# A change to a kernel

A Trainium2 kernel in Tile for eight cores. Each change is traced through the code before it is run; then its result is given, and at the end why.

## The inputs

From the reference program:

~~~python
D_MODEL = 1024
BATCH = 1
SEQ = 1024
DEPTH = 1
D_MIX = D_MODEL
D_A = D_MIX // 2
D_B = D_MIX - D_A
N_HEADS_A = 4
HEAD_DIM_A = D_A // N_HEADS_A
CHUNK = 128
N_GROUPS_B = 4
GROUP_DIM_B = D_B // N_GROUPS_B
D_IN = 3 * D_A + 2 * D_B
EPS = 1e-6
kernel_name = "hybrid_gmlp_fnet_encoder_layer"
_first_inputs = setup_float32
_narrow_inputs = setup_float32
_drawn_inputs = setup_float32
def setup_float32(seed: int = 0) -> dict:
    key = jax.random.key(0)
    ks = jax.random.split(key, 16)
    f32 = jnp.float32
    x = jax.random.normal(ks[0], (BATCH, SEQ, D_MODEL), f32)
    pre_g = 1.0 + 0.02 * jax.random.normal(ks[1], (DEPTH, D_MODEL), f32)
    post_g = 1.0 + 0.02 * jax.random.normal(ks[2], (DEPTH, D_MODEL), f32)
    w_in = jax.random.normal(ks[3], (DEPTH, D_MODEL, D_IN), f32) * D_MODEL ** -0.5
    ln_g = 1.0 + 0.02 * jax.random.normal(ks[4], (DEPTH, D_A), f32)
    ln_b = 0.02 * jax.random.normal(ks[5], (DEPTH, D_A), f32)
    w_s = jax.random.normal(ks[6], (DEPTH, N_HEADS_A, CHUNK, CHUNK), f32) * CHUNK ** -0.5
    b_s = 0.02 * jax.random.normal(ks[7], (DEPTH, N_HEADS_A, CHUNK), f32)
    w_f = jax.random.normal(ks[8], (DEPTH, N_GROUPS_B, GROUP_DIM_B, GROUP_DIM_B), f32) * GROUP_DIM_B ** -0.5
    b_f = 0.02 * jax.random.normal(ks[9], (DEPTH, N_GROUPS_B, GROUP_DIM_B), f32)
    w_out = jax.random.normal(ks[10], (DEPTH, D_MIX, D_MODEL), f32) * D_MIX ** -0.5
    return {"x": x, "pre_g": pre_g, "post_g": post_g, "w_in": w_in,
            "ln_g": ln_g, "ln_b": ln_b, "w_s": w_s, "b_s": b_s,
            "w_f": w_f, "b_f": b_f, "w_out": w_out}
def setup_float32(seed=0):
    import zlib
    import numpy as np
    out = dict(_first_inputs(seed))
    spreads = {}
    factors = {}
    for name, (base, spread) in spreads.items():
        noise = np.random.default_rng([zlib.crc32(name.encode()), seed]).standard_normal(out[name].shape)
        drawn = base * np.exp(spread * noise) if base else spread * noise
        out[name] = __import__('jax').numpy.asarray(drawn.astype(out[name].dtype))
    for name, factor in factors.items():
        out[name] = (out[name] * factor).astype(out[name].dtype)
    return out
def setup_float32(seed=0):
    out = dict(_narrow_inputs(seed))
    wider = {'post_g': 4.42, 'ln_g': 7.21, 'ln_b': 6.11, 'b_s': 6.78, 'b_f': 4.28}
    for name, times in wider.items():
        mean = out[name].mean()
        out[name] = (mean + times * (out[name] - mean)).astype(out[name].dtype)
    return out
def setup_float32(seed=0):
    import zlib
    import numpy as np
    out = dict(_drawn_inputs(seed))
    spreads = {}
    factors = {}
    for name, (base, spread) in spreads.items():
        noise = np.random.default_rng([zlib.crc32(name.encode()), seed]).standard_normal(out[name].shape)
        drawn = base * np.exp(spread * noise) if base else spread * noise
        out[name] = __import__('jax').numpy.asarray(drawn.astype(out[name].dtype))
    for name, factor in factors.items():
        out[name] = (out[name] * factor).astype(out[name].dtype)
    return out
def setup_inputs():
    return {k: jnp.asarray(v).astype(jnp.bfloat16) for k, v in setup_float32(0).items()}
~~~

## The kernel

This version passes the check below.

~~~python
import numpy as np
import ml_dtypes
import concourse.bass as bass
from concourse import mybir
from concourse.libnrt import PhysicalAddress, get_dma_mask_from_physical, logical_to_physical_core_id
BF = mybir.dt.bfloat16
F32 = mybir.dt.float32
ACT = mybir.ActivationFunctionType
ALU = mybir.AluOpType
ENG = mybir.EngineType
EPS = 1e-6
N = 1024
GROUP = [list(range(8))]
ARMS = 512
def input_shard_spec():
    half = (None, "core_a", None, None)
    return {
        "w_s": half,
        "w_f": half,
        "b_s": (None, "core_a", None),
        "b_f": (None, "core_a", None),
        "ln_g": (None, "core_a"),
        "ln_b": (None, "core_a"),
    }
def _tables():
    n = np.arange(N)
    seq = np.zeros((8, 128, 4, 258))
    low = np.zeros((8, 8, 258))
    for r in range(8):
        k = 128 * r + np.arange(129)
        ang = 2 * np.pi * ((n[:, None] * k[None, :]) % N) / N
        both = np.concatenate([np.cos(ang), np.sin(ang)], axis=1)
        for d in range(4):
            q = r ^ d
            seq[r, 1:, d] = both[q * 128 + 1:q * 128 + 128]
            low[r, d * 2] = (both[q * 128] + both[(7 - q) * 128]) / 2
            low[r, d * 2 + 1] = (both[q * 128] - both[(7 - q) * 128]) / 2
    d = np.arange(128)
    a2 = 2 * np.pi * ((d[:, None] * d[None, :]) % 128) / 128
    k = 1.0 / np.sqrt(N * 128.0)
    chan = np.concatenate([np.cos(a2) * k, -np.sin(a2) * k, np.eye(128)], axis=1)
    bf = ml_dtypes.bfloat16
    return seq.reshape(8 * 128, 4 * 258).astype(bf), low.reshape(64, 258).astype(bf), chan.astype(bf)
PIECES = [
    (0, 2, 3, 1),
    (0, 4, 5, 1),
    (0, 6, 7, 1),
    (0, 1, 4, 2),
    (0, 5, 8, 2),
    (1, 1, 4, 1),
    (1, 4, 7, 2),
    (1, 5, 8, 2),
]
EARLY = (2, 4)
def _core(arm, rank):
    logical = arm.logical - arm.logical % 8 + rank
    phys = logical_to_physical_core_id(logical, arm.node_id_4, trn_type="TRN2")
    pa = PhysicalAddress.from_phys(phys, node_id=arm.node_id_4)
    return pa, get_dma_mask_from_physical(arm.pa.phys, phys)
def kernel(tc, ins, outs):
    nc = tc.nc
    out = outs[0]
    seq_np, low_np, chan_np = _tables()
    seq_d = nc.inline_tensor(seq_np, name="seq_dft")
    low_d = nc.inline_tensor(low_np, name="low_dft")
    chan_d = nc.inline_tensor(chan_np, name="chan_dft")
    x_d = ins["x"][0]
    w_in = ins["w_in"][0]
    w_out = ins["w_out"][0]
    with (
        tc.sbuf_pool(name="sb", bufs=1) as sb,
        tc.psum_pool(name="ps", bufs=1) as ps,
    ):
        def S(shape, dt, name):
            return sb.tile(shape, dt, name=name)
        zall = S([128, 4, 512], BF, "zall")
        zlow = S([128, 256], BF, "zlow")
        nc.vector.memset(zlow[:], 0.0)
        stall = S([128, 2, 2, 6], F32, "stall")
        yrecv = S([128, N], BF, "yrecv")
        oall = S([128, 8, N], BF, "oall")
        with (
            tc.collective(
                replica_groups=GROUP,
                shared_outs=[zall[:], zlow[:], stall[:], yrecv[:], oall[:]],
                sems=14,
            ) as cc,
            tc.manual_schedule(engines={ENG.PE, ENG.Activation, ENG.DVE, ENG.SP, ENG.Pool}),
        ):
            _body(tc, ins, out, cc, S, ps, seq_d, low_d, chan_d, x_d, w_in, w_out, zall, zlow, stall, yrecv, oall)
def _body(tc, ins, out, cc, S, ps, seq_d, low_d, chan_d, x_d, w_in, w_out, zall, zlow, stall, yrecv, oall):
    nc = tc.nc
    z_sem, st_sem, done, y_sems, o_sems = cc.sems[0], cc.sems[1], cc.sems[2], cc.sems[3:6], cc.sems[6:14]
    def send(rank_of, dst, src, sem, split=None, block=False):
        for arm in tc.SwitchCoreId([ENG.Pool], n=ARMS):
            me = arm.logical % 8
            transfers = []
            used = 0
            for t, (target, d) in enumerate(rank_of(me)):
                pa, mask = _core(arm, target)
                if split:
                    mask &= split[t]
                used |= mask
                piece = src(d) if callable(src) else src
                transfers.append(
                    bass.RemoteDMATransfer(
                        dma_engine_mask=mask,
                        srcs=[piece],
                        dsts=[bass.Dst(dst(d), rid=pa.rid, pnc=pa.pnc, write_sem=sem.sem)],
                        alu_op=bass.HOSTGEN_ALU_COPY,
                    )
                )
            cc.remote_dma_fused(transfers, local_sem=done)
            cc.wait_inc(done, bin(used).count("1"), acquire_for_writing=[piece], block_collective=block)
    ident = S([128, 128], BF, "ident")
    chan = S([128, 256], BF, "chan")
    vecs = S([12, 128], BF, "vecs")
    x = S([128, 2, N], BF, "x")
    wz = S([128, 8, 256], BF, "wz")
    wvu = S([128, 8, 2, 256], BF, "wvu")
    wg = S([128, 8, 2, 256], BF, "wg")
    ws = S([128, 2, 128], BF, "ws")
    wf = S([128, 2, 128], BF, "wf")
    lnb = S([2, 256], BF, "lnb")
    rwb = S([2, 256], BF, "rwb")
    seq = S([128, 4, 258], BF, "seq")
    low = S([128, 258], BF, "low")
    wo = S([128, 4, N], BF, "wo")
    pog = S([128, N], BF, "pog")
    nc.scalar.dma_start(out=ident[:], in_=chan_d[:, 256:384])
    nc.scalar.dma_start(out=ws[:], in_=ins["w_s"][0].rearrange("h p q -> p h q"))
    nc.scalar.dma_start(out=vecs[0:8, :], in_=ins["pre_g"][0].rearrange("(j p) -> j p", p=128))
    nc.vector.memset(lnb[:], 1.0)
    nc.scalar.dma_start(out=lnb[0:1, :], in_=ins["ln_b"][0:1, :])
    nc.scalar.dma_start(out=rwb[1:2, :], in_=ins["b_s"].rearrange("l h p -> l (h p)"))
    one = S([128, 128], BF, "one")
    nc.gpsimd.memset(low[:], 0.0)
    mh = S([128, 2], F32, "mh")
    nc.vector.memset(mh[:], -0.5)
    nc.vector.memset(one[:], 1.0)
    junk = S([128, 2], BF, "junk")
    nc.scalar.activation(junk[:], mh[:], ACT.Gelu)
    sp_pid = nc.sync.partition_id()
    nc.sync.dma_start(out=x[:, 0, :], in_=x_d[bass.ds(896 - sp_pid * 128, 128), :])
    nc.sync.dma_start(out=x[:, 1, :], in_=x_d[bass.ds(sp_pid * 128, 128), :])
    sp_half = nc.sync.snap((sp_pid // 4) * 256)
    w4 = w_in.rearrange("(j p) (t e) -> p j t e", p=128, e=512)
    def load_w(dst, j, t):
        nc.sync.dma_start(out=dst, in_=w4[:, j:j + 4, t, bass.ds(sp_half, 256)])
    for j in (0, 4):
        load_w(wz[:, j:j + 4, :], j, 3)
    for j in (0, 4):
        load_w(wvu[:, j:j + 4, 1, :], j, 1)
        load_w(wvu[:, j:j + 4, 0, :], j, 0)
    for j in (0, 4):
        load_w(wg[:, j:j + 4, 0, :], j, 2)
        load_w(wg[:, j:j + 4, 1, :], j, 4)
    nc.sync.dma_start(out=vecs[8:10, :], in_=ins["ln_g"][0].rearrange("(j p) -> j p", p=128))
    nc.sync.dma_start(out=vecs[10:12, :], in_=ins["b_f"][0])
    nc.sync.dma_start(out=low[0:8, :], in_=low_d[bass.ds(sp_pid * 8, 8), :])
    def bank(name, k):
        return ps.tile([128, 512], F32, name=name, tag="proj%d" % k, bufs=1)
    def trbank(name):
        return ps.tile([128, 8, 128], BF, name=name, tag="tr", bufs=2)
    def ybank(c):
        return ps.tile([128, 512], F32, name="y_ps%d" % c, tag="y", bufs=2)
    sq = S([128, N], BF, "sq")
    ssx = S([128, 2], F32, "ssx")
    rst = S([128, 2], F32, "rst")
    hrst = S([128, 2], F32, "hrst")
    vt = S([128, 12], F32, "vt")
    hT = S([128, 2, 8, 128], BF, "hT")
    mirror = S([128, 128], BF, "mirror")
    zs = S([128, 2, 256], BF, "zs")
    warm = ybank(0)
    for _ in range(21):
        nc.tensor.matmul(warm[:, 0:128], one[:], one[:], start=True, stop=True)
    vt_ps = trbank("vt_ps")
    nc.tensor.transpose(vt_ps[:, 0, 0:8], vecs[0:8, :], ident[0:8, 0:8])
    nc.vector.tensor_copy(vt[:, 0:8], vt_ps[:, 0, 0:8])
    def square(i):
        nc.scalar.activation(sq[:], x[:, i, :], ACT.Square, scale=1.0 / 32, accum_out=ssx[:, i:i + 1])
    def x_half(i, j, tag, act=False):
        xt_ps = ps.tile([128, 8, 128], BF, name="xt_ps", tag=tag, bufs=2)
        for k in range(4):
            nc.tensor.transpose(xt_ps[:, k, :], x[:, i, (j + k) * 128:(j + k + 1) * 128], ident[:])
        if act:
            for k in range(j, j + 4):
                nc.scalar.activation(hT[:, i, k, :], xt_ps[:, k - j, :], ACT.Copy, scale=vt[:, k:k + 1])
        else:
            nc.vector.tensor_tensor(
                hT[:, i, j:j + 4, :], xt_ps[:, 0:4, :], vt[:, j:j + 4].unsqueeze(2).to_broadcast([128, 4, 128]), ALU.mult
            )
    wst = S([128, 2, 128], BF, "wst")
    mc = S([128, 3, 256], BF, "mc")
    tb = S([128, 256], BF, "tb")
    def const_wst():
        t = ps.tile([128, 8, 128], BF, name="wst_ps", tag="y", bufs=2)
        for h in range(2):
            nc.tensor.transpose(t[:, h, :], ws[:, h, :], ident[:])
        nc.vector.tensor_copy(wst[:], t[:, 0:2, :])
    def const_vt():
        p = trbank("vt2_ps")
        nc.tensor.transpose(p[:, 0, 0:12], vecs[:], ident[0:12, 0:12])
        nc.scalar.copy(vt[:, 8:12], p[:, 0, 8:12])
    def const_m():
        p = ybank(1)
        for i in range(2):
            nc.tensor.matmul(p[:, i * 256:(i + 1) * 256], chan[:, i * 128:(i + 1) * 128], wf[:].rearrange("p g e -> p (g e)"), start=True, stop=True)
        nc.scalar.copy(mc[:, 0:2, :].rearrange("p a b -> p (a b)"), p[:])
        nc.scalar.activation(mc[:, 2, :], p[:, 256:512], ACT.Copy, scale=-1.0)
    def const_rw():
        p = ybank(0)
        nc.tensor.matmul(p[0:1, 0:256], one[:, 0:1], wst[:].rearrange("p h q -> p (h q)"), start=True, stop=True)
        nc.scalar.copy(rwb[0:1, :], p[0:1, 0:256])
    def const_tb():
        p = ybank(1)
        for h in range(2):
            sl = slice(h * 128, h * 128 + 128)
            nc.tensor.matmul(p[:, sl], lnb[:, sl], rwb[:, sl], start=True, stop=True)
        return p
    z_ps = [bank("z_ps%d" % i, i) for i in range(2)]
    def z_half(i, j0):
        for j in range(j0, j0 + 4):
            nc.tensor.matmul(z_ps[i][:, 0:256], hT[:, i, j, :], wz[:, j, :], start=(j == 0), stop=(j == 7))
    nc.gpsimd.tensor_copy(mirror[:, 0:1], ident[:, 0:1])
    nc.gpsimd.tensor_copy(mirror[:, 1:128], ident[:, 127:0:-1])
    const_wst()
    for _ in range(4):
        nc.tensor.matmul(warm[:, 0:128], one[:], one[:], start=True, stop=True)
    square(0)
    x_half(0, 0, "tr")
    x_half(0, 4, "tr")
    const_rw()
    x_half(1, 4, "y", act=True)
    square(1)
    x_half(1, 0, "tr")
    tb_ps = const_tb()
    z_half(0, 0)
    nc.scalar.copy(tb[:], tb_ps[:, 0:256])
    nc.vector.tensor_scalar(rst[:], ssx[:], EPS, None, ALU.add)
    nc.gpsimd.tensor_tensor(rst[:], rst[:], mh[:], ALU.pow)
    z_half(0, 4)
    z_half(1, 0)
    z_half(1, 4)
    nc.vector.tensor_scalar(hrst[:], rst[:], 0.5, None, ALU.mult)
    for i in range(2):
        nc.scalar.activation(zs[:, i, :], z_ps[i][:, 0:256], ACT.Copy, scale=rst[:, i:i + 1])
    def fold():
        nc.tensor.matmul(z_ps[0][:, 256:512], mirror[:], zs[:, 0, :], start=True, stop=True)
        for t, op in enumerate((ALU.add, ALU.subtract)):
            nc.vector.tensor_tensor(zall[:, 0, t * 256:(t + 1) * 256], zs[:, 1, :], z_ps[0][:, 256:512], op)
        send(
            lambda me: [(me ^ d, d) for d in (1, 2, 3)],
            lambda d: zall[:, d, :],
            zall[:, 0, :],
            z_sem,
            split=[0x1F, 0x3E0, 0x7C00],
        )
        send(
            lambda me: [(me ^ d, d * 2 + t) for d in (1, 2, 3) for t in range(2)],
            lambda k: zlow[k:k + 1, :],
            lambda k: zall[0:1, 0, (k % 2) * 256:(k % 2) * 256 + 256],
            z_sem,
            split=[3 << 2 * k for k in range(6)],
        )
        cc.wait_inc(z_sem, 27, acquire=[zall[:, 1:4, :], zlow[2:8, :]])
        nc.gpsimd.memset(seq[0:1, 0, 0:1], 0.0)
        nc.sync.dma_start(out=zlow[0:2, :], in_=zall[0:1, 0, :].rearrange("o (t c) -> o t c", t=2))
        nc.sync.dma_start(out=seq[:].rearrange("p j k -> p (j k)"), in_=seq_d[bass.ds(sp_pid * 128, 128), :])
        nc.sync.dma_start(out=chan[:], in_=chan_d[:, 0:256])
        nc.sync.dma_start(out=wf[:], in_=ins["w_f"][0].rearrange("g c e -> c g e"))
    def load_wo(j):
        nc.sync.dma_start(out=wo[:, j:j + 2, :], in_=w_out[bass.ds(sp_half + j * 256, 256), :].rearrange("(j p) e -> p j e", p=128))
    vu = S([128, 2, 512], BF, "vu")
    mv = S([128, 2, 2], F32, "mv")
    vr = S([128, 2], F32, "vr")
    vn = S([128, 2, 256], BF, "vn")
    th = S([128, 2, 512], BF, "th")
    sig = S([128, 2, 512], BF, "sig")
    sg = S([128, 2, 512], BF, "sg")
    us = S([128, 2, 256], BF, "us")
    sgT = S([128, 2, 256], BF, "sgT")
    mx = S([128, 2, 256], BF, "mx")
    aT = S([128, 2, 256], BF, "aT")
    bT = S([128, 2, 256], BF, "bT")
    def proj(banks, w, i, j0):
        for j in range(j0, j0 + 4):
            nc.tensor.matmul(banks[i][:], hT[:, i, j, :], w[:, j].rearrange("p t e -> p (t e)"), start=(j == 0), stop=(j == 7))
    vps = [bank("vu_ps%d" % i, 2 + i) for i in range(2)]
    for e in (256, 0):
        for i in range(2):
            for j in range(4):
                nc.tensor.matmul(vps[i][:, e:e + 256], hT[:, i, j, :], wvu[:, j, e // 256, :], start=(e > 0 and j == 0), stop=False)
            if e == 0 and i == 0:
                fold()
    for i in range(2):
        proj(vps, wvu, i, 4)
        nc.scalar.activation(vu[:, i, :], vps[i][:], ACT.Gelu, scale=rst[:, i:i + 1])
        nc.vector.bn_stats(stall[:, i, 0, :], vu[:, i, 256:512])
    send(
        lambda me: [(7 - me, 0), (7 - me, 1)],
        lambda i: stall[:, 1 - i, 1, :],
        lambda i: stall[:, i, 0, :],
        st_sem,
        split=[0xFF, 0xFF00],
    )
    cc.wait_inc(st_sem, 8, acquire=[stall[:, :, 1, :]])
    nc.gpsimd.memset(wo[0:1, 0:3:2, 0:1], 0.0)
    load_wo(2)
    load_wo(0)
    nc.sync.dma_start(out=pog[:], in_=ins["post_g"][0:1, :].to_broadcast([128, N]))
    gps = [bank("g_ps0", 0), None]
    def act_gate(i):
        nc.scalar.activation(th[:, i, :], gps[i][:], ACT.Tanh, scale=hrst[:, i:i + 1])
    proj(gps, wg, 0, 0)
    for t in range(2):
        for j in range(4, 8):
            sl = slice(t * 256, t * 256 + 256)
            nc.tensor.matmul(gps[0][:, sl], hT[:, 0, j, :], wg[:, j, t, :], start=False, stop=(t == 1 and j == 7))
    act_gate(0)
    def norm_v():
        for k in range(2):
            nc.vector.bn_aggr(mv[:, k, :], stall[:, k].rearrange("p a b -> p (a b)"))
        nc.vector.tensor_scalar(vr[:], mv[:, :, 1], EPS, None, ALU.add)
        nc.gpsimd.tensor_tensor(vr[:], vr[:], mh[:], ALU.pow)
    def scale_v():
        for k in range(2):
            nc.vector.tensor_scalar(vn[:, k, :], vu[:, k, 256:512], mv[:, k, 0:1], vr[:, k:k + 1], ALU.subtract, ALU.mult)
    def gate(i):
        nc.vector.tensor_scalar(sig[:, i, :], th[:, i, :], 1.0, hrst[:, i:i + 1], ALU.add, ALU.mult)
        nc.vector.tensor_tensor(sg[:, i, :], sig[:, i, :], gps[i][:], ALU.mult)
    def gate_u(i):
        nc.vector.tensor_tensor(us[:, i, :], sg[:, i, 0:256], vu[:, i, 0:256], ALU.mult)
    def gate_tr(i, part):
        t = trbank("gt_ps")
        for h in range(2):
            a = us[:, i, h * 128:(h + 1) * 128] if part == 0 else sg[:, i, 256 + h * 128:384 + h * 128]
            nc.tensor.transpose(t[:, h, :], a, ident[:])
        t = t[:, 0:2, :].rearrange("p a b -> p (a b)")
        if part:
            nc.scalar.copy(sgT[:, i, :], t)
        return t
    uv = S([128, 2, 258], BF, "uv")
    def dft(g):
        p = bank("uv_ps", 0 if g else 3)
        for d in range(4):
            for t in range(2):
                sl = slice(t * 129, t * 129 + 129)
                lhs = zall[:, d, t * 256 + g * 128:t * 256 + g * 128 + 128]
                nc.tensor.matmul(p[:, sl], lhs, seq[:, d, sl], start=(d == 0 and t == 0), stop=False)
        nc.tensor.matmul(p[:, 0:258], zlow[:, g * 128:g * 128 + 128], low[:], start=False, stop=True)
        nc.scalar.copy(uv[:, g, :], p[:, 0:258])
    def mix(i, m):
        for h in range(2):
            nc.tensor.matmul(m[:, i * 256 + h * 128:i * 256 + h * 128 + 128], vn[:, i, h * 128:(h + 1) * 128], wst[:, h, :], start=True, stop=True)
    def chan_mix(i, p, g):
        if True:
            sl = slice(i * 256 + g * 128, i * 256 + g * 128 + 128)
            ml = slice(g * 128, g * 128 + 128)
            u = uv[:, g, 0:128] if i else uv[:, g, 128:0:-1]
            v = uv[:, g, 129:257] if i else uv[:, g, 257:129:-1]
            nc.tensor.matmul(p[:, sl], mc[:, 0, ml], u, start=True, stop=False)
            nc.tensor.matmul(p[:, sl], mc[:, 1 if i else 2, ml], v, start=False, stop=True)
    def mixed(i, m):
        for h in range(2):
            sl = slice(h * 128, h * 128 + 128)
            nc.vector.scalar_tensor_tensor(mx[:, i, sl], m[:, i * 256 + h * 128:i * 256 + h * 128 + 128], vt[:, 8 + h:9 + h], tb[:, sl], ALU.mult, ALU.add)
    def a_part(i, t):
        nc.vector.tensor_tensor(aT[:, i, :], mx[:, i, :], t, ALU.mult)
    def b_part(i, p):
        for g in range(2):
            sl = slice(g * 128, g * 128 + 128)
            nc.vector.scalar_tensor_tensor(bT[:, i, sl], p[:, i * 256 + g * 128:i * 256 + g * 128 + 128], vt[:, 10 + g:11 + g], sgT[:, i, sl], ALU.add, ALU.mult)
    def y_mm(i, y, sl, j, last):
        l = aT[:, i, j * 128:(j + 1) * 128] if j < 2 else bT[:, i, (j - 2) * 128:(j - 1) * 128]
        nc.tensor.matmul(y[:, 0:sl.stop - sl.start], l, wo[:, j, sl], start=(j == 2), stop=last)
    gh = [bank("g1_ps%d" % t, 1 + t) for t in range(2)]
    def g1_mm(j, t):
        nc.tensor.matmul(gh[t][:, 0:256], hT[:, 1, j, :], wg[:, j, t, :], start=(j == 0), stop=(j == 7))
    def g1_half(t):
        sl = slice(t * 256, t * 256 + 256)
        for j in range(4, 8):
            g1_mm(j, t)
        nc.scalar.activation(th[:, 1, sl], gh[t][:, 0:256], ACT.Tanh, scale=hrst[:, 1:2])
        nc.scalar.activation(sig[:, 1, sl], th[:, 1, sl], ACT.Identity, scale=hrst[:, 1:2], bias=hrst[:, 1:2])
    def gate1(t):
        sl = slice(t * 256, t * 256 + 256)
        nc.vector.tensor_tensor(sg[:, 1, sl], sig[:, 1, sl], gh[t][:, 0:256], ALU.mult)
    for j in range(4):
        for t in range(2):
            g1_mm(j, t)
    const_vt()
    const_m()
    gate(0)
    norm_v()
    gate_u(0)
    dft(0)
    gate_tr(0, 1)
    dft(1)
    tu = gate_tr(0, 0)
    scale_v()
    p0 = ybank(1)
    chan_mix(0, p0, 0)
    g1_half(1)
    chan_mix(0, p0, 1)
    b_part(0, p0)
    m = bank("mix_ps", 3)
    mix(0, m)
    mix(1, m)
    mixed(0, m)
    a_part(0, tu)
    g1_half(0)
    ysend = S([128, N], BF, "ysend")
    cols = [slice(0, 512), slice(512, 768), slice(768, 1024)]
    h = [slice(0, 512), slice(512, 1024)]
    y0 = [ybank(0), ybank(1)]
    def y_send(c):
        sl = cols[c]
        src = y0[0][:] if c == 0 else y0[1][:, sl.start - 512:sl.stop - 512]
        nc.scalar.copy(ysend[:, sl], src)
        send(lambda me: [(7 - me, 0)], lambda d: yrecv[:, sl], ysend[:, sl], y_sems[c], block=c == 2)
    p = bank("b_ps", 0)
    for j in (2, 3):
        y_mm(0, y0[0], h[0], j, False)
    for g in range(2):
        chan_mix(1, p, g)
    for j in (0, 1):
        y_mm(0, y0[0], h[0], j, j == 1)
    y_send(0)
    gate1(1)
    gate1(0)
    for j in (2, 3):
        y_mm(0, y0[1], h[1], j, False)
    gate_tr(1, 1)
    mixed(1, m)
    gate_u(1)
    b_part(1, p)
    for j in (0, 1):
        y_mm(0, y0[1], h[1], j, j == 1)
    tu = gate_tr(1, 0)
    y_send(1)
    y_send(2)
    a_part(1, tu)
    for c, sl in enumerate(cols):
        cc.wait_inc(y_sems[c], 8, acquire=[yrecv[:, sl]])
    ssy = S([128, 4], F32, "ssy")
    yr = S([128, 1], F32, "yr")
    yg = S([128, N], BF, "yg")
    yn = S([128, N], BF, "yn")
    o = S([128, N], BF, "o")
    y1 = [bank("y1_ps%d" % c, k) for c, k in enumerate((2, 1, 3))]
    pid = nc.partition_id(engines={ENG.SP, ENG.Activation})
    def receive(c):
        w = cols[c].stop - cols[c].start
        nc.tensor.matmul(y1[c][:, 0:w], ident[:], yrecv[:, cols[c]], start=False, stop=True)
        nc.scalar.activation(sq[:, cols[c]], y1[c][:, 0:w], ACT.Square, scale=1.0 / 32, accum_out=ssy[:, c:c + 1])
    def gain(c):
        nc.vector.tensor_tensor(yg[:, cols[c]], y1[c][:, 0:cols[c].stop - cols[c].start], pog[:, cols[c]], ALU.mult)
    for js in ((2, 3), (0, 1)):
        for c in range(3):
            for j in js:
                y_mm(1, y1[c], cols[c], j, False)
            if not js[0]:
                receive(c)
                if c == 0:
                    gain(0)
    nc.vector.tensor_tensor(ssy[:, 3:4], ssy[:, 0:1], ssy[:, 1:2], ALU.add)
    nc.vector.scalar_tensor_tensor(yr[:], ssy[:, 2:3], EPS, ssy[:, 3:4], ALU.add, ALU.add)
    nc.gpsimd.tensor_tensor(yr[:], yr[:], mh[:, 0:1], ALU.pow)
    gain(1)
    gain(2)
    nc.scalar.activation(yn[:, h[1]], yg[:, h[1]], ACT.Copy, scale=yr[:])
    for sl in (slice(0, 256), slice(256, 512)):
        nc.vector.scalar_tensor_tensor(o[:, sl], yg[:, sl], yr[:], x[:, 1, sl], ALU.mult, ALU.add)
    nc.vector.tensor_tensor(o[:, h[1]], yn[:, h[1]], x[:, 1, h[1]], ALU.add)
    rows = out[0].rearrange("(r p) e -> p r e", p=128)
    for arm in tc.SwitchCoreId([ENG.Pool], n=ARMS):
        me = arm.logical % 8
        if me:
            pa, mask = _core(arm, 0)
            parts = [slice(0, 256), slice(256, 512), h[1]] if me in EARLY else h
            for sl in parts:
                c = sl.start // 512
                sem = [s for s, (k, r0, r1, step) in zip(o_sems, PIECES) if k == c and me in range(r0, r1, step)][0]
                cc.remote_dma_fused(
                    [
                        bass.RemoteDMATransfer(
                            dma_engine_mask=mask,
                            srcs=[o[:, sl]],
                            dsts=[bass.Dst(oall[:, me, sl], rid=pa.rid, pnc=pa.pnc, write_sem=sem.sem)],
                            alu_op=bass.HOSTGEN_ALU_COPY,
                        )
                    ],
                    local_sem=done,
                )
                cc.wait_inc(done, bin(mask).count("1"), acquire_for_writing=[o[:, sl]], block_collective=sl is h[1])
        else:
            for sem, (c, r0, r1, step) in zip(o_sems, PIECES):
                inc = sum((16 if r < 4 else 8) * (2 if c == 0 and r in EARLY else 1) for r in range(r0, r1, step))
                cc.wait_inc(sem, inc, acquire=[oall[:, r, h[c]] for r in range(r0, r1, step)])
    with tc.If(pid == 0):
        nc.sync.dma_start(out=out[0, 0:128, :], in_=o[:])
        for c, r0, r1, step in PIECES:
            eng = nc.sync if r0 % 2 else nc.scalar
            eng.dma_start(out=rows[:, r0:r1:step, h[c]], in_=oall[:, r0:r1:step, h[c]])
~~~

## The check

Each version is built for the chip and then run in the instruction-level simulator with its race detector on. The run must end, and the outputs must be finite and agree with the reference within bounds. A version can fail by a data race, a semaphore race, a deadlock, NaN or inf, wrong values, a read of memory that it has not written, or a refusal by the build. The simulator fills memory that was never written with NaN and refuses most reads of bytes that still belong to an earlier tile. Tile gives a tile its slot at its first write; tiles of one tag take their slots in the order in which the code first writes them, while other ready work may be reordered; a deadlock over slots is found when the kernel is built. The race detector takes semaphore waits and drains, with what follows from them, as order. Queue order serves between TensorE's matmuls and transposes, except in the row-tile case below; on another engine it does not order a compute instruction's write after an earlier compute instruction's read, whatever the distance. It also counts as data races, when nothing orders them, two engines on one PSUM bank and 32-partition quadrant, reads included; two matmuls from different row tiles of one tiling mode into one bank and quadrant; and two Pool instructions in which different Q7 cores both read or both write the same 16 partitions, the cores being counted from each operand's start partition. A wait on an engine's compute instruction covers its earlier compute instructions. Most reads of SBUF or PSUM bytes last written under another tensor's name are refused, padding included.

## Change 1, to the kernel above

~~~diff
--- before.py
+++ after.py
@@ -47,7 +47,8 @@
     (0, 6, 7, 1),
     (0, 1, 4, 2),
     (0, 5, 8, 2),
-    (1, 1, 4, 1),
+    (1, 1, 3, 1),
+    (1, 3, 4, 1),
     (1, 4, 7, 2),
     (1, 5, 8, 2),
 ]
@@ -83,14 +84,14 @@
             tc.collective(
                 replica_groups=GROUP,
                 shared_outs=[zall[:], zlow[:], stall[:], yrecv[:], oall[:]],
-                sems=14,
+                sems=15,
             ) as cc,
             tc.manual_schedule(engines={ENG.PE, ENG.Activation, ENG.DVE, ENG.SP, ENG.Pool}),
         ):
             _body(tc, ins, out, cc, S, ps, seq_d, low_d, chan_d, x_d, w_in, w_out, zall, zlow, stall, yrecv, oall)
 def _body(tc, ins, out, cc, S, ps, seq_d, low_d, chan_d, x_d, w_in, w_out, zall, zlow, stall, yrecv, oall):
     nc = tc.nc
-    z_sem, st_sem, done, y_sems, o_sems = cc.sems[0], cc.sems[1], cc.sems[2], cc.sems[3:6], cc.sems[6:14]
+    z_sem, st_sem, done, y_sems, o_sems = cc.sems[0], cc.sems[1], cc.sems[2], cc.sems[3:6], cc.sems[6:15]
     def send(rank_of, dst, src, sem, split=None, block=False):
         for arm in tc.SwitchCoreId([ENG.Pool], n=ARMS):
             me = arm.logical % 8
@@ -238,8 +239,7 @@
     tb_ps = const_tb()
     z_half(0, 0)
     nc.scalar.copy(tb[:], tb_ps[:, 0:256])
-    nc.vector.tensor_scalar(rst[:], ssx[:], EPS, None, ALU.add)
-    nc.gpsimd.tensor_tensor(rst[:], rst[:], mh[:], ALU.pow)
+    nc.gpsimd.tensor_scalar(rst[:], ssx[:], EPS, -0.5, ALU.add, ALU.pow)
     z_half(0, 4)
     z_half(1, 0)
     z_half(1, 4)
@@ -322,8 +322,7 @@
     def norm_v():
         for k in range(2):
             nc.vector.bn_aggr(mv[:, k, :], stall[:, k].rearrange("p a b -> p (a b)"))
-        nc.vector.tensor_scalar(vr[:], mv[:, :, 1], EPS, None, ALU.add)
-        nc.gpsimd.tensor_tensor(vr[:], vr[:], mh[:], ALU.pow)
+        nc.gpsimd.tensor_scalar(vr[:], mv[:, :, 1], EPS, -0.5, ALU.add, ALU.pow)
     def scale_v():
         for k in range(2):
             nc.vector.tensor_scalar(vn[:, k, :], vu[:, k, 256:512], mv[:, k, 0:1], vr[:, k:k + 1], ALU.subtract, ALU.mult)
@@ -465,9 +464,8 @@
                 receive(c)
                 if c == 0:
                     gain(0)
-    nc.vector.tensor_tensor(ssy[:, 3:4], ssy[:, 0:1], ssy[:, 1:2], ALU.add)
-    nc.vector.scalar_tensor_tensor(yr[:], ssy[:, 2:3], EPS, ssy[:, 3:4], ALU.add, ALU.add)
-    nc.gpsimd.tensor_tensor(yr[:], yr[:], mh[:, 0:1], ALU.pow)
+    nc.vector.scalar_tensor_tensor(ssy[:, 3:4], ssy[:, 0:1], EPS, ssy[:, 1:2], ALU.add, ALU.add)
+    nc.gpsimd.tensor_scalar(yr[:], ssy[:, 2:3], ssy[:, 3:4], -0.5, ALU.add, ALU.pow)
     gain(1)
     gain(2)
     nc.scalar.activation(yn[:, h[1]], yg[:, h[1]], ACT.Copy, scale=yr[:])
~~~

### Trace

1. The hunks, in the diff's order.
 - `PIECES`: `(1, 1, 4, 1)` becomes `(1, 1, 3, 1)` and `(1, 3, 4, 1)`. There are nine rows, which touches the senders' semaphore choice, core 0's waits and the last output DMAs.
 - `sems=14` becomes `sems=15`, and `o_sems` becomes `cc.sems[6:15]`.
 - `rst`: a DVE add and a Pool pow against `mh` become one Pool `tensor_scalar` from `ssx` with two immediates.
 - `vr` in `norm_v`: the same fusion, reading `mv[:, :, 1]`.
 - `yr`: EPS moves into the DVE op that writes `ssy[:, 3:4]`. The last add and the pow become one Pool `tensor_scalar` with a pointer scalar and an immediate. No tile shape, pool tag or PSUM bank changes.

2. Coverage of `PIECES`. For c = 0 the rows give 2; 4; 6; 1, 3; 5, 7. For c = 1 they now give `range(1, 3)` = 1, 2; `range(3, 4)` = 3; `range(4, 7, 2)` = 4, 6; `range(5, 8, 2)` = 5, 7. Each of ranks 1 to 7 occurs exactly once per half, so the sender's `[...][0]` always finds one semaphore. The slice `6:15` has nine entries for nine rows, so `zip` drops none. Index 14 is the last of 15 and overlaps neither `cc.sems[3:6]` nor the first three.

3. Increments on those semaphores. Core 0 waits for `inc = sum((16 if r < 4 else 8) * ...)`. Row `(1, 1, 3, 1)` expects 16 + 16 = 32, the doubling being limited to `c == 0`. Row `(1, 3, 4, 1)` expects 16. The old row expected 48 for the same three senders, so the total is conserved.
 Rank 3 makes transfers over `h`. Its first half goes to row `(0, 1, 4, 2)`, and its second, `c = 512 // 512 = 1`, to the new row. Rank 2 is in `EARLY`, so it sends slices at 0, 256 and 512: two go to `(0, 2, 3, 1)` with expected count 32, and one to `(1, 1, 3, 1)`. Rank 7 goes to `(1, 5, 8, 2)`, whose expected count stays 8 + 8.
 Could a wait be met by a different sender's increments? Each semaphore is waited on once, for the full sum of all its senders, so no subset reaches it.

4. Reads of `oall` and the output DMAs. The wait for the new row has `acquire=[oall[:, 3, h[1]]]`, and row `(1, 1, 3, 1)` acquires ranks 1 and 2. The DMAs read `oall[:, 1:3:1, h[1]]` and `oall[:, 3:4:1, h[1]]`, which are exactly the acquired regions. Both have odd `r0` and go on `nc.sync`. The shape [128, 1, 512] is legal in the same way as rank 2's one-row piece, and the destination `rows[:, 3:4:1, h[1]]` is disjoint from the others. All of `out` rows 128 to 1023 is still written once. The semaphore total grows by one; the Trainium skill's overview gives 256 per core, and no printed line brings the kernel near that.

5. `nc.gpsimd.tensor_scalar(rst[:], ssx[:], EPS, -0.5, ALU.add, ALU.pow)`. Both columns of `ssx` are written before it, by `square(0)` and `square(1)` through `accum_out`, on ACT. Input and output are fp32 SBUF [128, 2], legal for Pool, which only lacks PSUM. The value is (ssx + EPS)^-0.5, as before.
 The old Pool op waited on DVE, which waited on ACT; now Pool depends on ACT directly, a dependency that Tile derives from `ssx`. Does any cycle appear? ACT's `square(1)` needs `x` and the ACT `x_half` before it, none of which needs a later Pool result. Pool ahead of this has the `low` memset and the `mirror` copies. None appears. Later readers, `hrst` on DVE and the `zs` and `vu` activations on ACT, take `rst` from its single writer. The former in-place rewrite of `rst` is gone.

6. `vr`. `bn_aggr` writes `mv[:, k, :]` for k = 0 and 1 on DVE, and Pool then reads `mv[:, :, 1]`, a [128, 2] fp32 view with an 8-byte step. The Trainium skill's GPSIMD page puts a cost cliff above 8 bytes, so even speed is untouched. `scale_v` reads `vr` on DVE after a Pool dependency, as it did. On Pool this op still follows the `st_sem` wait and the `wo` memset; `bn_aggr` needs the acquired `stall`, which is earlier on Pool. No circular wait follows.
 `mh` keeps one reader, the Gelu warm-up, and its memset stays, so nothing reads unwritten bytes.

7. The final statistic. `scalar_tensor_tensor(ssy[:, 3:4], ssy[:, 0:1], EPS, ssy[:, 1:2], ALU.add, ALU.add)` gives ssy0 + EPS + ssy1. Pool then gives (ssy2 + that)^-0.5. EPS is counted once, and the order of the fp32 sum alone changes. Columns 0, 1 and 2 are written by `receive(0..2)` on ACT and column 3 by DVE, all in code order before Pool reads. Pool needs one dependency on ACT and one on DVE, both visible as accesses to `ssy`.
 Operand form: a [128, 1] fp32 SBUF pointer with an immediate. `gate` uses a mixture on DVE with the immediate first. The Trainium skill does not say that a Pool `tensor_scalar` rejects a mixture, nor does it list its ALU ops; `ALU.pow` itself runs on Pool in the kernel before the change. This leaves a small build risk.

8. What the removed DVE wait used to order. The old DVE op into `yr` read `ssy[:, 2:3]`, so DVE stood behind ACT's `receive(2)` before `gain(1)` and `gain(2)`. The new DVE op needs only columns 0 and 1. Can `gain(2)` now read `y1[2]`, tag `proj3`, while ACT's Square reads that bank? Both are reads of one bank and quadrant, which the detector counts and which the Trainium skill's PSUM page says raises a collision.
 The two instructions access the same tile `y1[2]`, and Tile serializes any same-bank pair of different engines within a tensor, reads included. Thus `gain(2)` receives its own wait on `receive(2)`. The case of `gain(0)` shows the same need: it follows `receive(0)` with no `ssy` operation between. `gain(1)` follows `receive(1)` through the new `ssy` op, which reads column 1. While `gain(1)` reads `proj1`, ACT may read `proj3`, and those are different banks. The suspicion closes on the tile-level dependency.

9. Writes by two engines around `ssy`. DVE may write column 3 while ACT writes column 2; these are separate fp32 words, so no race follows. `yr` has one writer now, and its readers are the ACT `yn` activation and the two DVE `o` ops, after Pool. ACT's `yn` also needs `gain(1)` and `gain(2)`, which need `receive(2)`, earlier on ACT, so there is no cycle.

10. Pool cores. Every new Pool operand starts at partition 0 and spans 128 partitions, so core k handles 16k to 16k+15 in input, scalar and output alike. Neither the one-partition memsets of `seq` and `wo` nor the `mirror` copies start elsewhere, so no two cores meet on one 16-partition group.

11. Weighing. The semaphore counts balance, each new operand has an earlier writer, and the formulas are equal up to rounding. The riskiest new access is `gain(2)` reading `y1[2]` without the old indirect wait; it closes because ACT's Square and `gain(c)` read the same `y1[c]` tile, which Tile serializes. What remains is a builder objection to the Pool `tensor_scalar` form, which nothing printed supports. The forecast is a pass.

Verdict before the run: it passes the check (chance of passing: 87 in 100).

### Result

The version was refused by the build.

~~~text
AssertionError: tensor_scalar on nc.gpsimd: op0=add and op1=pow must each be one of bypass, add, subtract, mult, max, min, is_equal, is_gt, is_ge, is_le, is_lt, the Pool engine's TENSOR_SCALAR op set (neuron-cc: NCC_IXCG966 "Instruction engine check failed (Pool)"; a bit-vector op pair is a Vector-engine-only form there, NCC_IBIR766). not_equal and the bit-vector ops run on nc.vector.tensor_scalar; divide, pow, mod and abs_max on neither engine's tensor_scalar
~~~

## Trying a fix

The message rejects the pair `op0=add`, `op1=pow` of a `tensor_scalar` on `nc.gpsimd`: add is in the printed op set, pow is not, and pow runs on neither engine's `tensor_scalar`. The change wrote this pair three times, for `rst`, `vr` and `yr`. The builder probably stopped at `rst`, the first in program order. Before, each pow was a Pool `tensor_tensor` with `mh`, filled with -0.5. Step 7 carried that pow over to another instruction and doubted only the mixture of scalars. A repair that keeps the pow has to give (sum + EPS)^-0.5 with the pow in `tensor_tensor`. Keeping the adds on Pool retains the change's direct reads of `ssx`, `mv` and `ssy`; returning them to DVE would also do, but undoes more. EPS stays in column 3 of `ssy`, so `yr` needs only a plain sum.

~~~diff
--- before.py
+++ after.py
@@ -240,5 +240,6 @@
     z_half(0, 0)
     nc.scalar.copy(tb[:], tb_ps[:, 0:256])
-    nc.gpsimd.tensor_scalar(rst[:], ssx[:], EPS, -0.5, ALU.add, ALU.pow)
+    nc.gpsimd.tensor_scalar(rst[:], ssx[:], EPS, None, ALU.add)
+    nc.gpsimd.tensor_tensor(rst[:], rst[:], mh[:], ALU.pow)
     z_half(0, 4)
     z_half(1, 0)
@@ -323,5 +324,6 @@
         for k in range(2):
             nc.vector.bn_aggr(mv[:, k, :], stall[:, k].rearrange("p a b -> p (a b)"))
-        nc.gpsimd.tensor_scalar(vr[:], mv[:, :, 1], EPS, -0.5, ALU.add, ALU.pow)
+        nc.gpsimd.tensor_scalar(vr[:], mv[:, :, 1], EPS, None, ALU.add)
+        nc.gpsimd.tensor_tensor(vr[:], vr[:], mh[:], ALU.pow)
     def scale_v():
         for k in range(2):
@@ -466,5 +468,6 @@
                     gain(0)
     nc.vector.scalar_tensor_tensor(ssy[:, 3:4], ssy[:, 0:1], EPS, ssy[:, 1:2], ALU.add, ALU.add)
-    nc.gpsimd.tensor_scalar(yr[:], ssy[:, 2:3], ssy[:, 3:4], -0.5, ALU.add, ALU.pow)
+    nc.gpsimd.tensor_tensor(yr[:], ssy[:, 2:3], ssy[:, 3:4], ALU.add)
+    nc.gpsimd.tensor_tensor(yr[:], yr[:], mh[:, 0:1], ALU.pow)
     gain(1)
     gain(2)
~~~

Every pow is again the `tensor_tensor` form that built before, and the remaining Pool `tensor_scalar` ops use only add. The new risk is a read after a write between two Pool instructions; both use the same partitions per core, and Tile tracks the dependency. The build refusal may have hidden a fault in the ninth semaphore or in `gain(2)` without its old indirect wait, but the counts balance and Tile serializes accesses to `y1[2]`. A pass is likely. Chance of passing: 86 in 100.

The patched version passed the check.

The run confirms that the build accepts Pool add followed by a Pool `tensor_tensor` pow, and that the nine-row `PIECES` and fifteen semaphores pass with it; the patched version was not run on a chip. The patch cures the fault. It gives up the fusion into one instruction per statistic, but keeps the direct Pool reads. This run did not test the three hunks separately, so by it none is proven alone.

## Why change 1 failed

An ALU op is legal only for particular instructions of an engine. The rule that decides the case comes from the build's message: on either engine, `tensor_scalar` has no pow. What protected these lines before the change was the tile `mh`: it held the exponent as a second tensor, which made each pow a Pool `tensor_tensor`.

On a chip. The build refuses this version, so no program exists and nothing reaches a chip.

The trace in hindsight. Step 5 went wrong. It called the operands of the new `rst` instruction "legal for Pool, which only lacks PSUM", and accepted the instruction with them, having tested dtype, memory and shape but not the op. Step 6 passed the same form without asking. Step 7 came closest: besides the mixture of scalars it touched on the ALU ops, which the section on the fix leaves out, and then relied on "`ALU.pow` itself runs on Pool in the kernel before the change", which holds for `tensor_tensor` alone. Step 11 therefore forecast a pass, and its remark that nothing printed supports a builder objection overlooks a hint in the code.

That hint is `mh`: a whole tile memset to -0.5 serves as the exponent of every pow, with a separate DVE add for EPS before the `rst` and `vr` ones, where two immediates would have been shorter to write. It does not prove a refusal, but it was reason to doubt the fused form.

Step 6 also erred, without bearing on the result, in placing the `st_sem` wait on Pool. That `cc.wait_inc` has no `block_collective=True`, so it executes nothing, and this core's later accesses to `stall[:, :, 1, :]` wait for the count. The semaphore counts of steps 2 to 4 and the reasoning of step 8 are not contradicted: the patched version keeps the lines they rest on.

To carry over. When two instructions are fused into a Pool `tensor_scalar`, check each ALU op against that instruction's own op set; a pow that builds as a Pool `tensor_tensor` says nothing about `tensor_scalar`, which refuses it on Pool and on the Vector engine alike.
